# Encoder step: input rows loaded in two column halves, and the sums of squares for the band and fox RMS norms moved from GpSimd to VectorE with a pipelined normalise loop

A Trainium2 kernel in raw Bass, reviewed for correctness before it was run.

## The reference

~~~python
import jax, jax.numpy as jnp
from jax import lax
import numpy as np
D_MODEL = 2048
BATCH = 1
SEQ = 512
DEPTH = 1
DEC_BATCH = 1
DEC_SEQ = 64
PAST_LEN = 512
CHUNK = 64
HEAD_DIM = 128
D_A = D_MODEL // 2
N_BLOCKS_A = D_A // HEAD_DIM
H_B = D_MODEL // 4 // HEAD_DIM
H_C = D_MODEL // 4 // HEAD_DIM
D_B = H_B * HEAD_DIM
D_C = H_C * HEAD_DIM
D_MIX = D_A + D_B + D_C
CONV_W = 4
LRU_C = 8.0
N_PREV_CHUNKS = 8
BAND = N_PREV_CHUNKS * CHUNK
REL_CLIP = 256
N_REL = 2 * REL_CLIP + 1
D_FF = 4 * D_MODEL
D_IN = 2 * D_A + 3 * D_B + 3 * D_C + H_C
SPLITS = (D_A, 2 * D_A, 2 * D_A + D_B, 2 * D_A + 2 * D_B, 2 * D_A + 3 * D_B,
          2 * D_A + 3 * D_B + D_C, 2 * D_A + 3 * D_B + 2 * D_C, 2 * D_A + 3 * D_B + 3 * D_C)
ALPHA = (2 * DEPTH) ** 0.25
BETA = (8 * DEPTH) ** -0.25
Q_BLOCK = 128
SCALE = HEAD_DIM ** -0.5
LN_EPS = 1e-5
NEG = -1e30
kernel_name = "hybrid_streaming_encoder_step"
def _layer_norm(x, g, b):
    xf = x.astype(jnp.float32)
    mu = jnp.mean(xf, -1, keepdims=True)
    var = jnp.mean(jnp.square(xf - mu), -1, keepdims=True)
    return ((xf - mu) * lax.rsqrt(var + LN_EPS) * g + b).astype(x.dtype)
def _rms_norm(x, g):
    xf = x.astype(jnp.float32)
    return (xf * lax.rsqrt(jnp.mean(xf * xf, -1, keepdims=True) + LN_EPS) * g).astype(x.dtype)
def _project(x, w_in, b_forget):
    B, T = x.shape[:2]
    a_x, a_g, bq, bk, bv, cq, ck, cv, cf = jnp.split(jnp.einsum('btd,de->bte', x, w_in), SPLITS, axis=-1)
    heads = lambda t, n: t.reshape(B, T, n, HEAD_DIM)
    logf = jax.nn.log_sigmoid((cf + b_forget).astype(jnp.float32))
    return (a_x, a_g, heads(bq, H_B), heads(bk, H_B), heads(bv, H_B),
            heads(cq, H_C), heads(ck, H_C), heads(cv, H_C), logf)
def _lin_combine(c1, c2):
    a1, b1 = c1
    a2, b2 = c2
    return a1 * a2, a2 * b1 + b2
def _rglru(xa, conv_buf, h0, w_conv, b_conv, w_ra, b_ra, w_rx, b_rx, lam, reset_first):
    B, T, _ = xa.shape
    xe = jnp.concatenate([conv_buf.astype(xa.dtype), xa], axis=1)
    xc = b_conv + sum(w_conv[j] * xe[:, j:j + T] for j in range(CONV_W))
    xb = xc.reshape(B, T, N_BLOCKS_A, HEAD_DIM)
    r = jax.nn.sigmoid(jnp.einsum('btnd,nde->btne', xb, w_ra).reshape(B, T, D_A) + b_ra)
    i = jax.nn.sigmoid(jnp.einsum('btnd,nde->btne', xb, w_rx).reshape(B, T, D_A) + b_rx)
    log_a = -LRU_C * r.astype(jnp.float32) * jax.nn.softplus(-lam.astype(jnp.float32))
    a = jnp.exp(log_a)
    mult = jnp.sqrt(-jnp.expm1(2.0 * log_a))
    if reset_first:
        mult = mult.at[:, 0].set(1.0)
    u = mult * (i * xc).astype(jnp.float32)
    u = u.at[:, 0].add(a[:, 0] * h0.astype(jnp.float32))
    _, h = lax.associative_scan(_lin_combine, (a, u), axis=1)
    return h, xe[:, -(CONV_W - 1):], h[:, -1]
def _rel_bias(table, dist):
    return table[:, jnp.clip(dist, -REL_CLIP, REL_CLIP) + REL_CLIP].astype(jnp.float32)
def _band_prompt(q, k, v, rel_table):
    B, S = q.shape[:2]
    nc = S // CHUNK
    nk = (N_PREV_CHUNKS + 1) * CHUNK
    qc = q.reshape(B, nc, CHUNK, H_B, HEAD_DIM)
    pad = jnp.zeros((B, N_PREV_CHUNKS, CHUNK, H_B, HEAD_DIM), k.dtype)
    kp = jnp.concatenate([pad, k.reshape(B, nc, CHUNK, H_B, HEAD_DIM)], axis=1)
    vp = jnp.concatenate([pad, v.reshape(B, nc, CHUNK, H_B, HEAD_DIM)], axis=1)
    kband = jnp.concatenate([kp[:, j:j + nc] for j in range(N_PREV_CHUNKS + 1)], axis=2)
    vband = jnp.concatenate([vp[:, j:j + nc] for j in range(N_PREV_CHUNKS + 1)], axis=2)
    qi = jnp.arange(CHUNK)[:, None]
    km = jnp.arange(nk)[None, :]
    bias = _rel_bias(rel_table, BAND + qi - km)
    valid = (jnp.arange(nc)[:, None] * CHUNK - BAND + jnp.arange(nk)[None, :]) >= 0
    s = jnp.einsum('bnqhd,bnkhd->bnhqk', qc, kband).astype(jnp.float32) * SCALE + bias[None, None]
    s = jnp.where(valid[None, :, None, None, :], s, NEG)
    p = jax.nn.softmax(s, axis=-1).astype(v.dtype)
    o = jnp.einsum('bnhqk,bnkhd->bnqhd', p, vband)
    return o.reshape(B, S, D_B)
def _band_sample(q, k_new, v_new, k_cache, v_cache, rel_table):
    B, T = q.shape[:2]
    n_c = k_cache.shape[1]
    k = jnp.concatenate([k_cache.astype(k_new.dtype), k_new], axis=1)
    v = jnp.concatenate([v_cache.astype(v_new.dtype), v_new], axis=1)
    pos_k = jnp.concatenate([jnp.arange(n_c) - n_c, jnp.arange(T)])
    bias = _rel_bias(rel_table, jnp.arange(T)[:, None] - pos_k[None, :])
    s = jnp.einsum('bqhd,bkhd->bhqk', q, k).astype(jnp.float32) * SCALE + bias[None]
    p = jax.nn.softmax(s, axis=-1).astype(v.dtype)
    return jnp.einsum('bhqk,bkhd->bqhd', p, v).reshape(B, T, D_C)
def _fox_attend(q, fq, tq, k, v, fk, tk):
    s = jnp.einsum('bqhd,bkhd->bhqk', q, k).astype(jnp.float32) * SCALE
    s = s + (jnp.swapaxes(fq, 1, 2)[..., :, None] - jnp.swapaxes(fk, 1, 2)[..., None, :])
    s = jnp.where(tk[None, :] <= tq[:, None], s, NEG)
    p = jax.nn.softmax(s, axis=-1).astype(v.dtype)
    return jnp.einsum('bhqk,bkhd->bqhd', p, v)
def _fox_prompt(q, k, v, logf):
    B, S = q.shape[:2]
    F = jnp.cumsum(logf.astype(jnp.float32), axis=1)
    nb = S // Q_BLOCK
    qb = q.reshape(B, nb, Q_BLOCK, H_C, HEAD_DIM).transpose(1, 0, 2, 3, 4)
    fb = F.reshape(B, nb, Q_BLOCK, H_C).transpose(1, 0, 2, 3)
    tq = jnp.arange(S).reshape(nb, Q_BLOCK)
    tk = jnp.arange(S)
    o = lax.map(lambda blk: _fox_attend(blk[0], blk[1], blk[2], k, v, F, tk), (qb, fb, tq))
    return o.transpose(1, 0, 2, 3, 4).reshape(B, S, D_C)
def _fox_sample(q, k_new, v_new, logf_new, k_cache, v_cache, logf_cache):
    B, T = q.shape[:2]
    P = k_cache.shape[1]
    k = jnp.concatenate([k_cache.astype(k_new.dtype), k_new], axis=1)
    v = jnp.concatenate([v_cache.astype(v_new.dtype), v_new], axis=1)
    F = jnp.cumsum(jnp.concatenate([logf_cache.astype(jnp.float32), logf_new], axis=1), axis=1)
    o = _fox_attend(q, F[:, P:], P + jnp.arange(T), k, v, F, jnp.arange(P + T))
    return o.reshape(B, T, D_C)
def _finish_layer(x, y_a, y_b, y_c, g_mix, w_out, ln1_g, ln1_b, w_up, w_down, ln2_g, ln2_b):
    y = jnp.concatenate([_rms_norm(y_a, g_mix[:D_A]),
                         _rms_norm(y_b, g_mix[D_A:D_A + D_B]),
                         _rms_norm(y_c, g_mix[D_A + D_B:])], axis=-1)
    x = _layer_norm(ALPHA * x + jnp.einsum('btm,md->btd', y, w_out), ln1_g, ln1_b)
    hdn = jnp.square(jax.nn.relu(jnp.einsum('btd,df->btf', x, w_up)))
    return _layer_norm(ALPHA * x + jnp.einsum('btf,fd->btd', hdn, w_down), ln2_g, ln2_b)
def setup_inputs(seed: int = 0) -> dict:
    key = jax.random.key(seed)
    ks = jax.random.split(key, 32)
    f32 = jnp.float32
    nrm = lambda k, shape, s: jax.random.normal(k, shape, f32) * s
    band_rows = min(BAND, PAST_LEN)
    u = jax.random.uniform(ks[15], (DEPTH, D_A), f32, minval=0.9, maxval=0.999)
    a_base = u ** (1.0 / LRU_C)
    lru_lambda = jnp.log(a_base) - jnp.log1p(-a_base)
    return {
        "x_prompt": nrm(ks[0], (BATCH, SEQ, D_MODEL), 1.0),
        "x_sample": nrm(ks[1], (DEC_BATCH, DEC_SEQ, D_MODEL), 1.0),
        "state_conv": nrm(ks[2], (DEPTH, DEC_BATCH, CONV_W - 1, D_A), 1.0),
        "state_lru": nrm(ks[3], (DEPTH, DEC_BATCH, D_A), 0.5),
        "cache_band_k": nrm(ks[4], (DEPTH, DEC_BATCH, band_rows, H_B, HEAD_DIM), 1.0),
        "cache_band_v": nrm(ks[5], (DEPTH, DEC_BATCH, band_rows, H_B, HEAD_DIM), 1.0),
        "cache_fox_k": nrm(ks[6], (DEPTH, DEC_BATCH, PAST_LEN, H_C, HEAD_DIM), 1.0),
        "cache_fox_v": nrm(ks[7], (DEPTH, DEC_BATCH, PAST_LEN, H_C, HEAD_DIM), 1.0),
        "cache_fox_logf": jax.nn.log_sigmoid(nrm(ks[8], (DEPTH, DEC_BATCH, PAST_LEN, H_C), 1.0) + 4.0),
        "w_in": nrm(ks[9], (DEPTH, D_MODEL, D_IN), D_MODEL ** -0.5),
        "w_conv": nrm(ks[10], (DEPTH, CONV_W, D_A), CONV_W ** -0.5),
        "b_conv": nrm(ks[11], (DEPTH, D_A), 0.02),
        "w_rg_a": nrm(ks[12], (DEPTH, N_BLOCKS_A, HEAD_DIM, HEAD_DIM), HEAD_DIM ** -0.5),
        "b_rg_a": nrm(ks[13], (DEPTH, D_A), 0.02),
        "w_rg_x": nrm(ks[14], (DEPTH, N_BLOCKS_A, HEAD_DIM, HEAD_DIM), HEAD_DIM ** -0.5),
        "b_rg_x": nrm(ks[16], (DEPTH, D_A), 0.02),
        "lru_lambda": lru_lambda,
        "rel_bias": nrm(ks[17], (DEPTH, H_B, N_REL), 0.2),
        "b_forget": jax.random.uniform(ks[18], (DEPTH, H_C), f32, minval=2.0, maxval=6.0),
        "g_mix": 1.0 + nrm(ks[19], (DEPTH, D_MIX), 0.02),
        "w_out": nrm(ks[20], (DEPTH, D_MIX, D_MODEL), BETA * D_MIX ** -0.5),
        "ln1_g": 1.0 + nrm(ks[21], (DEPTH, D_MODEL), 0.02),
        "ln1_b": nrm(ks[22], (DEPTH, D_MODEL), 0.02),
        "w_up": nrm(ks[23], (DEPTH, D_MODEL, D_FF), D_MODEL ** -0.5),
        "w_down": nrm(ks[24], (DEPTH, D_FF, D_MODEL), BETA * D_FF ** -0.5),
        "ln2_g": 1.0 + nrm(ks[25], (DEPTH, D_MODEL), 0.02),
        "ln2_b": nrm(ks[26], (DEPTH, D_MODEL), 0.02),
    }
def reference(x_prompt, x_sample, state_conv, state_lru, cache_band_k, cache_band_v,
              cache_fox_k, cache_fox_v, cache_fox_logf, w_in, w_conv, b_conv, w_rg_a, b_rg_a,
              w_rg_x, b_rg_x, lru_lambda, rel_bias, b_forget, g_mix, w_out, ln1_g, ln1_b,
              w_up, w_down, ln2_g, ln2_b):
    xp, xs = x_prompt, x_sample
    Bp, S = xp.shape[:2]
    n_band_p = min(BAND, S)
    p_conv, p_lru, p_bk, p_bv, p_fk, p_fv, p_fl = [], [], [], [], [], [], []
    s_conv, s_lru, s_bk, s_bv, s_fk, s_fv, s_fl = [], [], [], [], [], [], []
    for l in range(DEPTH):
        lru_w = (w_conv[l], b_conv[l], w_rg_a[l], b_rg_a[l], w_rg_x[l], b_rg_x[l], lru_lambda[l])
        out_w = (g_mix[l], w_out[l], ln1_g[l], ln1_b[l], w_up[l], w_down[l], ln2_g[l], ln2_b[l])
        a_x, a_g, bq, bk, bv, cq, ck, cv, logf = _project(xp, w_in[l], b_forget[l])
        h, buf, h_last = _rglru(a_x, jnp.zeros((Bp, CONV_W - 1, D_A), xp.dtype),
                                jnp.zeros((Bp, D_A), jnp.float32), *lru_w, reset_first=True)
        y_a = h.astype(xp.dtype) * jax.nn.gelu(a_g)
        y_b = _band_prompt(bq, bk, bv, rel_bias[l])
        y_c = _fox_prompt(cq, ck, cv, logf)
        xp = _finish_layer(xp, y_a, y_b, y_c, *out_w)
        p_conv.append(buf)
        p_lru.append(h_last)
        p_bk.append(bk[:, S - n_band_p:])
        p_bv.append(bv[:, S - n_band_p:])
        p_fk.append(ck)
        p_fv.append(cv)
        p_fl.append(logf)
        a_x, a_g, bq, bk, bv, cq, ck, cv, logf = _project(xs, w_in[l], b_forget[l])
        h, buf, h_last = _rglru(a_x, state_conv[l], state_lru[l], *lru_w, reset_first=False)
        y_a = h.astype(xs.dtype) * jax.nn.gelu(a_g)
        y_b = _band_sample(bq, bk, bv, cache_band_k[l], cache_band_v[l], rel_bias[l])
        y_c = _fox_sample(cq, ck, cv, logf, cache_fox_k[l], cache_fox_v[l], cache_fox_logf[l])
        xs = _finish_layer(xs, y_a, y_b, y_c, *out_w)
        s_conv.append(buf)
        s_lru.append(h_last)
        s_bk.append(bk)
        s_bv.append(bv)
        s_fk.append(ck)
        s_fv.append(cv)
        s_fl.append(logf)
    st = lambda xs_list: jnp.stack(xs_list, axis=0)
    return (xp, xs,
            st(p_conv), st(p_lru), st(p_bk), st(p_bv), st(p_fk), st(p_fv), st(p_fl),
            st(s_conv), st(s_lru), st(s_bk), st(s_bv), st(s_fk), st(s_fv), st(s_fl))
_drawn_inputs = setup_inputs
def setup_inputs(seed=0):
    import zlib
    import numpy as np
    out = dict(_drawn_inputs(seed))
    spreads = {}
    factors = {'cache_fox_logf': 3.941,
     'b_rg_a': 8.0,
     'b_rg_x': 7.335,
     'g_mix': 6.185,
     'ln1_b': 2.686,
     'ln2_g': 2.724,
     'ln2_b': 2.899}
    for name, (base, spread) in spreads.items():
        noise = np.random.default_rng([zlib.crc32(name.encode()), seed]).standard_normal(out[name].shape)
        drawn = base * np.exp(spread * noise) if base else spread * noise
        out[name] = __import__('jax').numpy.asarray(drawn.astype(out[name].dtype))
    for name, factor in factors.items():
        out[name] = (out[name] * factor).astype(out[name].dtype)
    return out
~~~

## The kernel before

This version passed the check below.

Parts that the change does not touch are left out, as marked.

~~~python
import concourse.bass as bass
from concourse import mybir
from contextlib import ExitStack
F32, F32R = mybir.dt.float32, mybir.dt.float32r
ALU, ACT, AX = mybir.AluOpType, mybir.ActivationFunctionType, mybir.AxisListType
D, SEQ, DEC, PAST, HD, DA, DFF = 2048, 512, 64, 512, 128, 1024, 8192
TOK, HALF = SEQ + DEC, (SEQ + DEC) // 2
KT = D // 128
NA = DA // 128
NH = 4
CONV = 4
NREL, CLIP = 513, 256
D_IN = 2 * DA + 6 * NH * HD + NH
F_COL = D_IN - NH
ALPHA, SCALE, EPS, NEG = 2.0 ** 0.25, HD ** -0.5, 1e-5, -1e30
GELU0 = 0.7978845608028654
GELU1 = GELU0 * 0.044715
UK, UC = 8, 256
G_A = 0
G_B = G_A + 8
G_O1 = G_B + 12
G_O2 = G_O1 + 4
G_U0 = G_O2 + 4
G_D0 = G_U0 + 4
G_C = G_D0 + 4
N_CHUNK, FT = 8, 8
MID = N_CHUNK - 2
# ... lines 28 to 33 left out
C_C = C_D0 + 8
C_U7 = C_C + 12 * MID
C_D7 = C_U7 + 4
SHIFT = (8, -8)
TX = TOK + 2
TT = 5
XW = 584
CW = 580
S_AT = SEQ + CONV - 1
S_LEN = [128, 256, 384, SEQ, PAST + DEC]
S_OFF = [0, 128, 384, 768, 1280]
S_ALL = sum(S_LEN)
BW = 640
REV = BW - 1 - CLIP
EW = 768
def encoder_step(nc, x_prompt, x_sample, state_conv, state_lru, band_k, band_v, fox_k, fox_v, fox_logf,
# ... lines 50 to 54 left out
    with ctx:
        def sb(name, shape, dt=F32):
            return ctx.enter_context(nc.sbuf_tensor(name, shape, dt))
        def sem(name):
            return ctx.enter_context(nc.semaphore(name))
        class Region:
            def __init__(self):
                self.stack = ExitStack()
            def sb(self, name, shape, dt=F32):
                return self.stack.enter_context(nc.sbuf_tensor(name, shape, dt))
            def close(self):
                self.stack.close()
        RAW = [sb(f"raw{s}", [128, UK, UC]) for s in range(2)]
        WH = [sb(f"w_hi{s}", [128, UK, UC], F32R) for s in range(2)]
        WL = [sb(f"w_lo{s}", [128, UK, UC], F32R) for s in range(2)]
# ... lines 70 to 77 left out
        LROW = sb("last_rows", [64, 128])
# ... lines 79 to 81 left out
        LFT = sb("logf_rows", [128, 5, NH])
        FQ = sb("f_rows", [128, 5, NH])
        wb = sb("w_up_shift", [128, 2])
        alpha_b = sb("alpha_b", [128, KT])
        MV = sb("row_mean_var", [128, TT, 2])
        RST = sb("row_rstd", [128, TT])
        GM, L1G, L1B = (VT1[:, 16 * i:16 * i + 16] for i in range(3))
        WC, BC = VT1[:, 48:80], VT1[:, 80:88]
        H0, SC = VT2[:, 16:24], VT2[:, 24:48]
        r = Region()
        M = r.sb("band_bias", [128, NH, BW])
        r.close()
        r = Region()
        BF = r.sb("fox_bias", [128, S_ALL])
# ... lines 96 to 100 left out
        RT = [r.sb(f"relu{m}", [128, TOK]) for m in range(2)]
        RS = r.sb("rstd", [128, TOK])
        ST = r.sb("row_stats", [128, TT, 8, 6])
# ... lines 104 to 106 left out
        XL = r.sb("x_lo", [128, KT, TX], F32R)
# ... lines 108 to 112 left out
        ROW_S = r.sb("y_rows_s", [DEC, D])
        GR, BR = r.sb("ln2_g_rows", [128, D]), r.sb("ln2_b_rows", [128, D])
        r.close()
        R = sb("resid", [128, KT, TX])
        r = Region()
        XH = r.sb("x_hi", [128, KT, TOK], F32R)
        r.close()
        r = Region()
        YH = r.sb("y_hi", [128, KT, TOK], F32R)
# ... lines 122 to 126 left out
        ROWS = r.sb("y_rows", [128, 4, D])
# ... lines 128 to 130 left out
        S = r.sb("scores", [128, S_ALL])
        PT = r.sb("probs_t", [128, 4, SEQ])
        PTS = r.sb("probs_t_s", [128, 5, DEC])
# ... lines 134 to 136 left out
        XROW = r.sb("x_rows", [128, 4, D])
        VR1 = r.sb("vec_rows1", [96, 128])
        VR2 = r.sb("vec_rows2", [48, 128])
        CFL = r.sb("cache_logf", [128, 4, NH])
        r.close()
        r = Region()
        YF = r.sb("y_f32", [128, KT, TOK])
        r.close()
        r = Region()
        YL = r.sb("y_lo", [128, KT, TOK], F32R)
# ... lines 147 to 149 left out
        STG = r.sb("stage", [128, 2, TOK])
        GI = r.sb("gelu_in", [128, TOK])
        TH = r.sb("gelu_tanh", [128, TOK])
        GG = r.sb("gelu_gg", [128, TOK])
        FP = r.sb("f_cum_prompt", [NH, TOK])
        FS = r.sb("f_cum_sample", [NH, PAST + DEC])
        SSA = r.sb("ss_a", [128, TOK])
        r.close()
        ACC = sb("acc", [128, KT, TOK])
        r = Region()
        XROWS = r.sb("x_rows_s", [DEC, D])
        REL = r.sb("rel_table", [NH, NREL])
        EXT = r.sb("rel_reversed", [NH, EW])
        r.sb("x_lo_gap", [128, NA * XW - D - NREL - EW])
        ZT, ZA, ZB, ZC = (r.sb(n, [NH, TOK]) for n in ("z", "za", "zb", "zc"))
        CL = r.sb("cache_logf_t", [NH, PAST])
        LZ = r.sb("lz", [128, 4, NA])
        r.close()
        r = Region()
        XA = r.sb("conv_in", [128, NA, XW])
        XC, TR, TI, AA, T1, UX, HS = (r.sb(n, [128, CW]) for n in ("xc", "tr", "ti", "a", "t1", "u", "h"))
        WRA, WRX = (r.sb(n, [128, HD]) for n in ("w_ra", "w_rx"))
        r.close()
        r = Region()
        QF, KF, VF = ([r.sb(f"{n}{i}", [128, TOK]) for i in range(2)] for n in "qkv")
        KC = r.sb("kc", [128, 4, HD])
        VC = [r.sb(f"vc{i}", [128, 4, HD]) for i in range(2)]
        FB = r.sb("f_all", [128, SEQ + PAST + DEC])
        KCT = r.sb("kct", [128, PAST])
        VT, KTM = ([r.sb(f"{n}t{i}", [128, 5, HD]) for i in range(2)] for n in "vk")
# ... lines 180 to 182 left out
        NQ = [NQ0, NQ1, NQ2]
        r.close()
        r = Region()
        HHI = r.sb("h_hi", [128, FT, TOK], F32R)
        HLO = r.sb("h_lo", [128, FT, TOK], F32R)
        r.close()
        sb("region_h", [128, KT * TOK])
        PS = ctx.enter_context(nc.psum_tensor("psum", [128, 8, 512], F32))
        PSF = PS[:, :, :].rearrange("p b c -> p (b c)")
        QS = nc.dram_tensor("qkv_scratch", [6 * NH, 128, TOK], F32).ap()
        EXD = nc.dram_tensor("rel_reversed_dram", [NH, EW], F32).ap()
        FD = nc.dram_tensor("f_dram", [NH, SEQ + PAST + DEC], F32).ap()
        REP = nc.dram_tensor("rel_repeated", [NH, 128, EW], F32).ap()
        raw_in = [sem(f"raw_in{s}") for s in range(2)]
        hi_done, lo_done = sem("hi_done"), sem("lo_done")
        unit_done = sem("unit_done")
        m0_done = sem("m0_done")
        ev = [sem(f"evacuated{m}") for m in range(2)]
        x_in, vec_in, cf_clear = sem("x_in"), sem("vec_in"), sem("cf_clear")
        const_done, vec_t, vec_done = sem("const_done"), sem("vec_t"), sem("vec_done")
        xt_done, xh_done, xl_done = sem("xt_done"), sem("xh_done"), sem("xl_done")
        rel_in, ext_done, ext_out, rep_out = sem("rel_in"), sem("ext_done"), sem("ext_out"), sem("rep_out")
        m_in, m_done, pool_m = sem("m_in"), sem("m_done"), sem("pool_m")
        act_c, dve_c, pool_c = sem("act_chain"), sem("dve_chain"), sem("pool_chain")
        z_abs, z_exp, z_u, z_ln, z_fwd = sem("z_abs"), sem("z_exp"), sem("z_u"), sem("z_ln"), sem("z_fwd")
        f_done, ft_done, ftc_done = sem("f_done"), sem("ft_done"), sem("ftc_done")
        xa_init, last_a = sem("xa_init"), sem("last_a")
        gw_in, conv_done, gate_done = sem("gate_w_in"), sem("conv_done"), sem("gate_done")
        a_done, ti_done, th_done, gi_done = sem("a_done"), sem("ti_done"), sem("th_done"), sem("gi_done")
        a2_done, m2_done, sq_done, sq_fix = sem("a2_done"), sem("m2_done"), sem("sq_done"), sem("sq_fix")
        scan_done, y_done, ss_done = sem("scan_done"), sem("y_done"), sem("ss_done")
        stg_done = sem("stg_done")
        stg_out = [sem(f"stg_out{m}") for m in range(2)]
        r_alpha, r_init = sem("r_alpha"), sem("r_init")
# ... lines 217 to 222 left out
        pv_done, yv = sem("pv_done"), sem("yv")
        ysq, yss, y_mm, y_sd, y_rs, y_g = (sem(n) for n in ("ysq", "yss", "y_mm", "y_sd", "y_rs", "y_g"))
        yh_done, y_ready = sem("yh_done"), sem("y_ready")
        r_done = sem("r_done")
        x1h_done, acc_init, x1_ready = sem("x1h_done"), sem("acc_init"), sem("x1_ready")
# ... lines 228 to 291 left out
        def lo(dve, G, s):
            dve.wait_ge(hi_done, G * 2 + (s + 2))
            dve.tensor_tensor(WL[s][:, :, :], RAW[s][:, :, :], WH[s][:, :, :].bitcast(F32),
                              ALU.subtract).then_inc(lo_done, 1)
        def products(pe, m, s, k, kk, X, Y, first, final, to=None):
            to = m if to is None else to
            a, b = WH[s][:, k, 128 * m:128 * m + 128], WL[s][:, k, 128 * m:128 * m + 128]
            last_mm = None
            for n, (w, x) in enumerate(((a, X), (a, Y), (b, X))):
                for h, c in ((0, HALF), (1, X.shape[-1] - HALF)):
                    last_mm = pe.matmul(PS[:, 2 * to + h, 0:c], w, x[:, kk, HALF * h:HALF * h + c],
                                        start=(first and n == 0), stop=(final and n == 2))
            return last_mm
        def group(pe, G, frees, X, Y, after_a=None):
            for s in range(2):
                pe.wait_ge(lo_done, G * 2 + (s + 3))
                for m in range(2):
# ... lines 309 to 315 left out
                    elif s == 1:
                        mm.then_inc(m0_done, 1)
                if s == 0 and after_a is not None:
                    after_a()
        def narrow(pe, G, s, C, X, Y, k0, ready=None, at=0):
            pe.wait_ge(lo_done, G * 2 + (s + 3))
            for m in range(2):
                pe.wait_ge(*free(m, C))
                for k in range(UK):
                    if ready is not None and s == 0 and m == 0:
                        pe.wait_ge(ready, at + (k + 1))
                    mm = products(pe, m, s, k, k0 + k, X, Y, k == 0, k == UK - 1)
                mm.then_inc(unit_done if m else m0_done, 1)
        block = ctx.enter_context(nc.Block())
        @block.sync
        def _(sp):
            for t in range(4):
                sp.dma_start(XROW[:, t, :], x_prompt[128 * t:128 * t + 128, :]).then_inc(x_in, 16)
            sp.dma_start(XROWS[:, :], x_sample).then_inc(x_in, 16)
            sp.wait_ge(cf_clear, 1)
            with nc.allow_non_contiguous_dma(reason="4 columns"):
                sp.dma_start(raw_f[:, :, 0:NH], w_f).then_inc(raw_in[1], 16)
            with sp.Fori(0, 20) as i:
                load_group(sp, i, [w_view["in"][:, UK * s:UK * s + UK, bass.ds(i * UC, UC)] for s in range(2)])
            load_group(sp, G_O1, [w_view["out"][:, 0:UK, UC * s:UC * s + UC] for s in range(2)])
            for m in range(2):
                sp.wait_ge(stg_out[m], 16 * 13)
            sp.wait_ge(ss_done, NA)
            sp.wait_ge(last_a, 2 * (CONV - 1))
            sp.wait_ge(fd_out, 32)
            def load_heads(q, it, kc, vc):
                for par in range(2):
                    hc = it * 2 + (4 * q + par)
                    h = it * 2 + par
                    sp.wait_ge(pv_done, hc + 1)
                    for dst, n in ((QF, 0), (KF, 1), (VF, 2)):
                        sp.dma_start(dst[par][:, :], one_dram(QS, h + NH * (3 * q + n))).then_inc(att_in[par], 16)
                    sp.dma_start(VC[par][:, :, :], cache_head(vc, h)).then_inc(att_in[par], 16)
                    sp.wait_ge(tp, hc * 4 + 1)
                    sp.dma_start(KC[:, :, :], cache_head(kc, h)).then_inc(att_in[par], 16)
                    x = it * 2 + (4 * q + par + 2)
                    rows, x = (slice(0, UK), x) if not isinstance(x, int) or x < 8 else (slice(UK, 2 * UK), x - 8)
                    load(sp, hc + (2 * G_O1 + 3), par, w_view["out"][:, rows, bass.ds(x * UC, UC)])
                    if q:
# ... lines 360 to 385 left out
            for done_, n, t in ((row_yp, 1, 0), (row_y, 1, 2), (row_yp, 2, 1), (row_y, 2, 3), (row_y, 3, 4)):
                sp.wait_ge(done_, n)
                dst, src = (y_prompt[128 * t:128 * t + 128, :], ROWS[:, t, :]) if t < 4 else (y_sample, ROW_S[:, :])
                sp.dma_start(dst, src).then_inc(out_rows, 16)
            sp.wait_ge(out_rows, 16 * TT)
            sp.wait_ge(stores, 16 * 6)
# ... lines 392 to 394 left out
        def _(act):
# ... lines 396 to 399 left out
            for dst, at, src in rows:
                v = src.rearrange("a (t p) -> (a t) p", p=128)
                act.dma_start(dst[at:at + v.shape[0], :], v).then_inc(vec_in, 16)
            act.dma_start(CFL[:, :, :], fox_logf.rearrange("(j p) h -> p j h", p=128)).then_inc(vec_in, 16)
            with nc.allow_non_contiguous_dma(reason="4 numbers"):
                act.dma_start(tiny[0:NH, 0:1], b_forget.rearrange("a h -> h a")).then_inc(vec_in, 16)
            for k in range(KT):
                act.wait_ge(xt_done, k + 1)
# ... lines 408 to 441 left out
            with act.Fori(0, 4) as i:
                hi(act, i + (G_A + 5), 0)
                for m in range(2):
                    act.wait_ge(*done(m, i + (G_A + 4), 1, i + (G_A + 4)))
                    act.activation(halves(one(YF, i * 2 + m)), pair(m), ACT.Copy).then_inc(ev[m], 1)
                hi(act, i + (G_A + 5), 1)
            act.wait_ge(ft_done, 1)
# ... lines 449 to 493 left out
            for k in range(KT):
                act.activation(R[:, k, 0:TOK], XL[:, k, 0:TOK].bitcast(F32), ACT.Copy, scale=ALPHA).then_inc(r_alpha, 1)
                if 0 <= k - 2 < NA:
                    act.wait_ge(r_init, k - 1)
                    act.wait_ge(ya_done, k - 1)
                    act.activation(YH[:, k - 2, :], YF[:, k - 2, :], ACT.Copy).then_inc(yh_done, 1)
            act.wait_ge(r_init, KT)
            def head(q, it, par, out_k, out_v, new_k, new_v):
# ... lines 502 to 508 left out
                def new_rows():
# ... lines 510 to 515 left out
                    for dst, src in ((cache_head(out_k, h), KTM[par][:, 0:4, :]), (cache_head(out_v, h), VT[par][:, 0:4, :]),
                                     (row_head(new_k, h), KTM[par][0:DEC, 4, :]), (row_head(new_v, h), VT[par][0:DEC, 4, :])):
                        act.dma_start(dst, src).then_inc(kv_out[par], 16)
                def exp(i):
                    n = DEC if i == 4 else 128
                    act.wait_ge(mx, hc * 5 + (i + 1))
                    act.activation(tile_s(i, n), tile_s(i, n), ACT.Exp, bias=small[0:n, i, 0:1],
                                   accum_out=small[0:n, i, 1:2]).then_inc(ex, 1)
                def copy_pt(i):
                    act.wait_ge(pt, hc * 5 + (i + 1))
                    b = 6 + i % 2
                    if i < 4:
                        act.activation(PT[:, 0:i + 1, 128 * i:128 * i + 128],
                                       PS[:, b, 0:128 * (i + 1)].rearrange("p (j c) -> p j c", c=128), ACT.Copy).then_inc(ptc, 1)
                    else:
                        act.activation(PTS[:, 0:4, :], PS[:, b, 0:4 * DEC].rearrange("p (j c) -> p j c", c=DEC), ACT.Copy)
                        act.activation(PTS[0:DEC, 4, :], PS[0:DEC, b, 4 * DEC:5 * DEC], ACT.Copy).then_inc(ptc, 1)
# ... lines 533 to 536 left out
                    exp(i)
                for i in range(5):
                    copy_pt(i)
                act.wait_ge(pv_done, hc + 3)
                act.activation(one(YF, h + (NA + NH * q)), PSF[:, 2048:2048 + TOK], ACT.Copy).then_inc(yv, 1)
                hi(act, it + (G_O1 + 1 + 2 * q), par)
            with act.Fori(0, 2) as it:
                for par in range(2):
                    head(0, it, par, p_bk, p_bv, s_bk, s_bv)
            with act.Fori(0, 2) as it:
                for par in range(2):
                    head(1, it, par, p_fk, p_fv, s_fk, s_fv)
            act.wait_ge(yv, 9)
            act.wait_ge(mx, 40)
            for t in range(8):
                if t >= 2:
                    act.wait_ge(yss, t - 1)
                act.activation((Q2, Q3)[t % 2][:, :], YF[:, NA + t, :], ACT.Square).then_inc(ysq, 1)
            for q, n in enumerate((Q0, Q1)):
                act.wait_ge(y_mm, q + 1)
                act.activation(halves(n[:, :]), PS[:, 2 + 2 * q:4 + 2 * q, 0:HALF], ACT.Sqrt, bias=eps[:, :],
                               scale=1.0 / (NH * HD)).then_inc(y_sd, 1)
            for k in range(NA, KT):
                act.wait_ge(y_g, k - NA + 1)
                act.activation(YH[:, k, :], YF[:, k, :], ACT.Copy).then_inc(yh_done, 1)
            act.wait_ge(last_t, 1)
            act.activation(LROW[:, :], PS[0:64, 6, 0:128], ACT.Copy).then_inc(last_c, 1)
            act.wait_ge(last_c, 1)
            for at, dst in ((0, p_conv), (24, s_conv), (48, p_lru), (56, s_lru)):
                v = dst.rearrange("a (t p) -> (a t) p", p=128)
                act.dma_start(v, LROW[at:at + v.shape[0], :]).then_inc(stores, 16)
            with act.Fori(0, 4) as j:
                for s in range(2):
# ... lines 570 to 574 left out
            for k in range(KT):
                act.wait_ge(ln_xc, k + 1)
                act.activation(X1H[:, k, 0:TOK], R[:, k, 0:TOK], ACT.Identity, scale=L1G[:, k:k + 1]).then_inc(x1h_done, 1)
                if k >= 3:
                    act.wait_ge(ln_ss, k - 2)
                act.activation(NQ[k % 3][:, :], R[:, k, 0:TOK], ACT.Square).then_inc(ln_sq, 1)
                if k == 11:
                    hi(act, G_U0 + 1, 0)
# ... lines 583 to 624 left out
            def rows_copy(u):
                c = slice(UC * u, UC * u + UC)
                for q, (dst, src) in enumerate(((ROWS[:, 0:2, c], PS[:, 4, :].rearrange("p (q c) -> p q c", q=2)),
                                                (ROWS[:, 2:4, c], PS[:, 5, :].rearrange("p (q c) -> p q c", q=2)),
                                                (ROW_S[:, c], PS[0:DEC, 6, 0:UC]))):
                    act.wait_ge(rows_t, 3 * u + q + 1)
                    act.activation(dst, src, ACT.Copy).then_inc(rows_c, 1)
            for u in range(8):
                if u < 6:
# ... lines 634 to 645 left out
        def _(dve):
# ... lines 647 to 654 left out
            for k in range(KT):
                dve.wait_ge(xh_done, k + 1)
                dve.tensor_tensor(XL[:, k, 0:TOK], PSF[:, 1024 * (k % 4):1024 * (k % 4) + TOK], XH[:, k, :].bitcast(F32),
                                  ALU.subtract).then_inc(xl_done, 1)
            dve.wait_ge(hi_done, 1)
            dve.tensor_tensor(WL[1][:, :, :], RAW[1][:, :, :], WH[1][:, :, :].bitcast(F32), ALU.subtract).then_inc(lo_done, 1)
            lo(dve, 0, 0)
            dve.wait_ge(vec_done, 2)
# ... lines 663 to 668 left out
            for z, e, u, ln, out in cases:
                dve.tensor_scalar(u, e, 1.0, None, ALU.add).then_inc(z_u, 1)
            dve.wait_ge(z_ln, 2)
            for z, e, u, ln, out in cases:
# ... lines 673 to 694 left out
            with dve.Fori(0, NA) as i:
# ... lines 696 to 702 left out
                j = CONV - 1
                dve.scalar_tensor_tensor(XC[:, :], xa[:, j:j + CW], tap(j), XC[:, :], ALU.mult, ALU.add).then_inc(conv_done, 1)
                lo(dve, i + (G_B + 1), 0)
                dve.wait_ge(ti_done, i + 1)
                chain(dve.scalar_tensor_tensor(UX[:, :], TI[:, :], 1.0, XC[:, :], ALU.add, ALU.mult))
                dve.wait_ge(a2_done, i + 1)
                dve.scalar_tensor_tensor(T1[:, :], HS[:, :], 1.0, T1[:, :], ALU.add, ALU.mult).then_inc(m2_done, 1)
                dve.wait_ge(th_done, i + 1)
                dve.scalar_tensor_tensor(GG[:, :], TH[:, :], 1.0, g, ALU.add, ALU.mult)
# ... lines 712 to 724 left out
            for k in range(NA):
                dve.scalar_tensor_tensor(YF[:, k, :], YF[:, k, :], GM[:, k:k + 1], SSA[:, :], ALU.mult, ALU.mult).then_inc(ya_done, 1)
            with dve.Fori(10, 12) as i:
                for s in range(2):
                    lo(dve, i + (G_B + 1), s)
            for k in range(KT):
                dve.wait_ge(r_alpha, k + 1)
                dve.scalar_tensor_tensor(R[:, k, 0:TOK], XH[:, k, :].bitcast(F32), ALPHA, R[:, k, 0:TOK], ALU.mult, ALU.add).then_inc(r_init, 1)
                if 0 <= k - 2 < NA:
                    dve.wait_ge(yh_done, k - 1)
                    dve.tensor_tensor(YL[:, k - 2, :], YF[:, k - 2, :], YH[:, k - 2, :].bitcast(F32), ALU.subtract).then_inc(y_ready, 1)
            dve.wait_ge(r_init, KT)
            dve.wait_ge(m_done, 1)
            def head(q, it, par):
# ... lines 739 to 741 left out
                def score(i):
# ... lines 743 to 747 left out
                    else:
                        at = 0 if i == 4 else 512 - 128 * i
                        bias = one(M, h)[0:n, at:at + S_LEN[i]]
                    src = PSF[0:n, 2048:2048 + TOK] if i == 4 else PS[:, 2 + i % 2, 0:S_LEN[i]]
                    chain(dve.scalar_tensor_tensor(tile_s(i, n), src, SCALE, bias, ALU.mult, ALU.add))
                    dve.tensor_reduce(small[0:n, i, 0:1], tile_s(i, n), AX.X, ALU.max, negate=True).then_inc(mx, 1)
                def normalise(i):
                    n = DEC if i == 4 else 128
                    dve.wait_ge(ex, hc * 5 + (i + 1))
                    chain(dve.reciprocal(small[0:n, i, 2:3], small[0:n, i, 1:2]))
                    dve.tensor_scalar(tile_s(i, n), tile_s(i, n), small[0:n, i, 2:3], None, ALU.mult).then_inc(pn, 1)
                def project(m):
                    G, C = it + (G_O1 + 2 * q), it * 2 + (C_O1 + 4 * q + par)
                    dve.wait_ge(*done(m, G, par, C))
                    t = halves(one(R, hc * 2 + m)[:, 0:TOK])
                    dve.tensor_tensor(t, pair(0), t, ALU.add).then_inc(ev[0], 1)
                score(0)
                score(1)
                score(2)
                normalise(0)
                score(3)
                normalise(1)
                score(4)
                project(0)
                for i in range(2, 5):
                    normalise(i)
                project(1)
                lo(dve, it + (G_O1 + 1 + 2 * q), par)
                if par == 1:
                    chain.leave()
            for q in range(2):
                with dve.Fori(0, 2) as it:
                    for par in range(2):
                        head(q, it, par)
            for q, n in enumerate((Q0, Q1)):
                dve.wait_ge(y_sd, q + 1)
                chain(dve.reciprocal(n[:, :], n[:, :]))
                for t in range(NH):
                    k = NA + NH * q + t
                    dve.scalar_tensor_tensor(YF[:, k, :], YF[:, k, :], GM[:, k:k + 1], n[:, :], ALU.mult, ALU.mult).then_inc(y_g, 1)
                    dve.wait_ge(yh_done, k + 1)
                    dve.tensor_tensor(YL[:, k, :], YF[:, k, :], YH[:, k, :].bitcast(F32), ALU.subtract).then_inc(y_ready, 1)
            def add_tile(T, t, m, G, s, C):
                dve.wait_ge(*done(m, G, s, C))
                at = halves(one(T, t)[:, 0:TOK])
                dve.tensor_tensor(at, pair(m), at, ALU.add).then_inc(ev[m], 1)
            with dve.Fori(0, 4) as j:
                for s in range(2):
                    for m in range(2):
                        add_tile(R, j * 4 + (2 * s + m), m, j + G_O2, s, j * 2 + (C_O2 + s))
                    lo(dve, j + (G_O2 + 1), s)
            dve.wait_ge(b_hi, 2)
            for c in range(2):
                dve.tensor_tensor(X1L[:, :, TOK + c], L1B, X1H[:, :, TOK + c].bitcast(F32), ALU.subtract)
            def x1_lo(k):
                dve.wait_ge(x1h_done, k + 1)
                dve.wait_ge(ln_sq, k + 1)
                dve.scalar_tensor_tensor(X1L[:, k, 0:TOK], R[:, k, 0:TOK], L1G[:, k:k + 1], X1H[:, k, 0:TOK].bitcast(F32),
                                         ALU.mult, ALU.subtract).then_inc(x1_ready, 1)
            dve.wait_ge(ln_mm1, 1)
            for m in range(2):
                dve.wait_ge(ev[m], C_U0 + 1 + SHIFT[m])
            for k in range(KT + 2):
                if k < KT:
                    t = halves(R[:, k, 0:TOK])
                    dve.scalar_tensor_tensor(t, pair(2), -1.0 / D, t, ALU.mult, ALU.add).then_inc(ln_xc, 1)
                if k >= 2:
                    x1_lo(k - 2)
# ... lines 816 to 825 left out
            def relu_lo(m, t, count):
                dve.wait_ge(hh_done, count + 1)
                dve.tensor_tensor(one(HLO, t), RT[m][:, :], one(HHI, t).bitcast(F32), ALU.subtract).then_inc(h_ready, 1)
            for j in range(4):
                if j:
                    lo(dve, G_U0 + j + 1, 0)
                else:
                    lo(dve, G_U0 + 1, 1)
                    dve.wait_ge(ln_sd, 1)
                    dve.reciprocal(RS[:, :], ND[:, :]).then_inc(ln_rs, 1)
                    dve.wait_ge(ln_rs, 1)
                for m in range(2):
# ... lines 838 to 889 left out
            dve.reciprocal(RST[:, 0:4], RST[:, 0:4])
            dve.reciprocal(RST[0:DEC, 4:5], RST[0:DEC, 4:5]).then_inc(row_rs, 1)
            dve.wait_ge(row_rs, 1)
            gain(1).then_inc(row_g, 1)
            for t in range(2, TT):
                chain(gain(t))
                n = n_rows(t)
                dve.scalar_tensor_tensor(rows(t), rows(t), RST[0:n, t:t + 1], BR[0:n, :], ALU.mult, ALU.add).then_inc(row_y, 1)
        @block.gpsimd
        def _(pool):
            chain = Chain(pool, pool_c)
            pool.memset(raw_f, 0.0).then_inc(cf_clear, 1)
            chain(pool.memset(ident[:, :], 0.0))
            pool.affine_select(out=ident[:, :], in_=ident[:, :], compare_op=ALU.not_equal, fill=1.0, base=0,
# ... lines 904 to 934 left out
            with pool.Fori(0, NA) as i:
# ... lines 936 to 954 left out
                settle(pool)
                pool.tensor_tensor(SSA[:, :], SSA[:, :], GI[:, :], ALU.add).then_inc(ss_done, 1)
                pool.wait_ge(ss_done, i + 1)
                chain.leave()
            pool.dma_start(FD[:, 0:SEQ], FP[:, 0:SEQ]).then_inc(fd_out, 16)
            pool.dma_start(FD[:, SEQ:], FS[:, :]).then_inc(fd_out, 16)
            pool.wait_ge(ftc_done, 2)
            for h in range(NH):
                pool.wait_ge(fb_in, 16 * (h + 1))
                for i in range(5):
                    n = DEC if i == 4 else 128
                    src = FB[0:n, SEQ:SEQ + PAST + DEC] if i == 4 else FB[:, 0:S_LEN[i]]
                    at = BF[0:n, S_OFF[i]:S_OFF[i] + S_LEN[i]]
                    diag = BF[0:n, S_OFF[i] + S_LEN[i] - n:S_OFF[i] + S_LEN[i]]
                    pool.wait_ge(mx, 5 * (h + NH - 1) + (i + 1 if h else 5))
                    chain(pool.tensor_scalar(at, src, -1.0, FQ[0:n, i, h:h + 1], ALU.mult, ALU.add))
                    pool.affine_select(out=diag, in_=diag, compare_op=ALU.is_ge, fill=NEG, base=0,
                                       pattern=[[-1, n]], channel_multiplier=1).then_inc(bf_done, 1)
            for t in range(8):
                n = (Q0, Q1)[t // 4]
                pool.wait_ge(ysq, t + 1)
                if t % 4 == 0:
                    pool.tensor_copy(n[:, :], (Q2, Q3)[t % 2][:, :]).then_inc(yss, 1)
                else:
                    pool.tensor_tensor(n[:, :], n[:, :], (Q2, Q3)[t % 2][:, :], ALU.add).then_inc(yss, 1)
                pool.wait_ge(yss, t + 1)
            pool.wait_ge(pv_done, 10)
            for k in range(KT):
                pool.wait_ge(ev[k % 2], C_O2 + k // 2 + 2 + SHIFT[k % 2])
                if k == 0:
                    pool.tensor_copy(NS[:, :], R[:, 0, 0:TOK]).then_inc(ln_sum, 1)
                else:
                    pool.tensor_tensor(NS[:, :], NS[:, :], R[:, k, 0:TOK], ALU.add).then_inc(ln_sum, 1)
                pool.wait_ge(ln_sum, k + 1)
            pool.wait_ge(ln_mm1, 1)
            for k in range(KT):
                pool.wait_ge(ln_sq, k + 1)
                if k == 0:
                    pool.tensor_copy(NS[:, :], NQ[0][:, :]).then_inc(ln_ss, 1)
                else:
                    pool.tensor_tensor(NS[:, :], NS[:, :], NQ[k % 3][:, :], ALU.add).then_inc(ln_ss, 1)
                pool.wait_ge(ln_ss, k + 1)
            def times_gain(k):
                pool.wait_ge(x1_ready, k + 1)
                chain(pool.tensor_tensor(ACC[:, k, :], X1H[:, k, 0:TOK].bitcast(F32), X1L[:, k, 0:TOK].bitcast(F32), ALU.add))
            for k in range(3):
                times_gain(k)
            pool.wait_ge(ln_rs, 1)
            for k in range(KT):
                pool.tensor_tensor(ACC[:, k, :], ACC[:, k, :], RS[:, :], ALU.mult).then_inc(acc_mul, 1)
                if k + 3 < KT:
                    times_gain(k + 3)
            pool.wait_ge(unit_done, 2 * G_D7 + 2)
            pool.dma_start(GR[:, :], ln2_g.to_broadcast([128, D])).then_inc(gb_in, 16)
            pool.dma_start(BR[:, :], ln2_b.to_broadcast([128, D])).then_inc(gb_in, 16)
            pool.wait_ge(gb_in, 32)
            for t in range(2):
                pool.wait_ge(row_g2, t + 1)
                pool.tensor_tensor(ROWS[:, t, :], ROWS[:, t, :], BR[:, :], ALU.add).then_inc(row_yp, 1)
        @block.tensor
        def _(pe):
            pe.wait_ge(const_done, 3)
            pe.wait_ge(x_in, 80)
            for k in range(KT):
                if k >= 4:
                    pe.wait_ge(xl_done, k - 3)
                b = 2 * (k % 4)
                for t in range(4):
                    pe.transpose(PS[:, b, 128 * t:128 * t + 128], XROW[:, t, 128 * k:128 * k + 128], ident[:, :])
                pe.transpose(PS[:, b + 1, 0:DEC], XROWS[:, 128 * k:128 * k + 128], ident[0:DEC, 0:DEC]).then_inc(xt_done, 1)
            pe.wait_ge(vec_in, 16 * 12)
            pe.wait_ge(xl_done, KT)
            pe.transpose(PS[:, 4, 0:96], VR1[:, :], ident[0:96, 0:96])
            pe.transpose(PS[:, 5, 0:48], VR2[:, :], ident[0:48, 0:48])
            for j in range(4):
                t = pe.transpose(PS[0:NH, 6, 128 * j:128 * j + 128], CFL[:, j, :], ident[:, :])
            t.then_inc(vec_t, 1)
            pe.wait_ge(lo_done, 2)
            n = 0
            for w, x in ((wh_f, XH), (wh_f, XL), (wl_f, XH)):
# ... lines 1035 to 1048 left out
            pe.wait_ge(ftc_done, 2)
            with pe.Fori(0, NA) as i:
                def gates():
                    pe.wait_ge(gw_in, i * 32 + 32)
# ... lines 1053 to 1061 left out
            with pe.Fori(NA, 10) as i:
                plain(i)
            pe.wait_ge(ss_done, NA)
            for h in range(2):
                mm = pe.matmul(PS[:, 4 + h, 0:HALF], ones[:, :], SSA[:, HALF * h:HALF * h + HALF], start=True, stop=True)
# ... lines 1067 to 1070 left out
            def head(q, it, par):
                hc = it * 2 + (4 * q + par)
                def unit(m, k0, k1):
# ... lines 1074 to 1077 left out
                    for k in range(k0, k1):
                        if m == 0:
                            pe.wait_ge(y_ready, k + 1)
                        mm = products(pe, m, par, k, k, YH, YL, k == 0, k == UK - 1, to=0)
                    if k1 == UK:
                        mm.then_inc(unit_done if m else m0_done, 1)
                def transposes(b, src):
                    for j in range(4):
# ... lines 1086 to 1128 left out
                unit(1, 6, 8)
                pe.wait_ge(ptc, hc * 5 + 5)
                for j in range(4):
                    pe.matmul(PS[:, 4, 128 * j:SEQ], VT[par][:, j, :], PT[:, j, 128 * j:SEQ], start=(j == 0), stop=(j == 3))
                for j in range(4):
                    pe.matmul(PS[:, 5, 0:DEC], VC[par][:, j, :], PTS[:, j, :], start=(j == 0), stop=False)
                pe.matmul(PS[:, 5, 0:DEC], VT[par][0:DEC, 4, :], PTS[0:DEC, 4, :], start=False, stop=True).then_inc(pv_done, 1)
            for q in range(2):
                with pe.Fori(0, 2) as it:
                    for par in range(2):
                        head(q, it, par)
            pe.wait_ge(last_a, 2 * (CONV - 1))
            pe.transpose(PS[0:64, 6, 0:128], last[:, :], ident[:, :]).then_inc(last_t, 1)
            pe.wait_ge(yv, 9)
            for q, n in enumerate((Q0, Q1)):
                pe.wait_ge(yss, 4 * q + 4)
                for h in range(2):
                    mm = pe.matmul(PS[:, 2 + 2 * q + h, 0:HALF], ones[:, :], n[:, HALF * h:HALF * h + HALF], start=True, stop=True)
                mm.then_inc(y_mm, 1)
            pe.wait_ge(y_sd, 2)
            with pe.Fori(0, 4) as j:
                for s in range(2):
                    narrow(pe, j + G_O2, s, j * 2 + (C_O2 + s), YH, YL, UK, ready=y_ready, at=UK)
            pe.wait_ge(ln_sum, KT)
            for h in range(2):
                mm = pe.matmul(PS[:, 4 + h, 0:HALF], ones[:, :], NS[:, HALF * h:HALF * h + HALF], start=True, stop=True)
            mm.then_inc(ln_mm1, 1)
            for s in range(2):
                pe.wait_ge(lo_done, G_U0 * 2 + (s + 3))
                for k in range(UK):
                    kk = UK * s + k
                    pe.wait_ge(x1_ready, kk + 1)
                    for m in range(2):
                        if kk == 0:
                            pe.wait_ge(*free(m, C_U0))
                        mm = products(pe, m, s, k, kk, X1H, X1L, kk == 0, kk == KT - 1)
                        if kk == KT - 1 and m == 0:
                            mm.then_inc(m0_done, 1)
                mm.then_inc(unit_done, 1)
            for s in range(2):
                pe.wait_ge(lo_done, (G_U0 + 1) * 2 + (s + 3))
                for m in range(2):
                    if s == 0 and m == 1:
                        pe.wait_ge(ln_sd, 1)
                    for k in range(UK):
                        kk = UK * s + k
                        mm = products(pe, m, s, k, kk, X1H, X1L, kk == 0, kk == KT - 1, to=m + 2)
                        if kk == 3 and m == 0:
                            pe.wait_ge(ln_ss, KT)
                            for h in range(2):
# ... lines 1179 to 1216 left out
_INS = ["x_prompt", "x_sample", "state_conv", "state_lru", "cache_band_k", "cache_band_v", "cache_fox_k", "cache_fox_v",
        "cache_fox_logf", "w_in", "w_conv", "b_conv", "w_rg_a", "b_rg_a", "w_rg_x", "b_rg_x", "lru_lambda", "rel_bias",
        "b_forget", "g_mix", "w_out", "ln1_g", "ln1_b", "w_up", "w_down", "ln2_g", "ln2_b"]
_IN_SHAPES = {
# ... lines 1221 to 1226 left out
_OUTS = [((SEQ, D), (1, SEQ, D)), ((DEC, D), (1, DEC, D)),
# ... lines 1228 to 1231 left out
def kernel(**inputs):
# ... lines 1233 to 1237 left out
    for name in _INS:
        a = _np.ascontiguousarray(inputs[name]).reshape(_IN_SHAPES[name])
        arrays[f"in_{name}"] = a
        args.append(nc.dram_tensor(f"in_{name}", a.shape, F32, kind="ExternalInput").ap())
    for i, (shape, _) in enumerate(_OUTS):
        args.append(nc.dram_tensor(f"out_{i}", shape, F32, kind="ExternalOutput").ap())
# ... lines 1244 to 1247 left out
~~~

## The change

The first transposes should start once half of the input columns have landed, so the row loads are split into two column halves, each with its own completion semaphore. The sums of squares for the two attention branches leave GpSimd. ScalarE writes the first square of each branch straight into the accumulator, and VectorE adds the other three. The normalise loop is skewed by one tile, so VectorE scales tile `k` while ScalarE rounds tile `k-1` to its high part.

~~~diff
--- before.py
+++ after.py
@@ -197,9 +197,10 @@
         hi_done, lo_done = sem("hi_done"), sem("lo_done")
         unit_done = sem("unit_done")
         m0_done = sem("m0_done")
         ev = [sem(f"evacuated{m}") for m in range(2)]
-        x_in, vec_in, cf_clear = sem("x_in"), sem("vec_in"), sem("cf_clear")
+        x_in = [sem(f"x_in{p}") for p in range(2)]
+        vec_in, cf_clear = sem("vec_in"), sem("cf_clear")
         const_done, vec_t, vec_done = sem("const_done"), sem("vec_t"), sem("vec_done")
         xt_done, xh_done, xl_done = sem("xt_done"), sem("xh_done"), sem("xl_done")
         rel_in, ext_done, ext_out, rep_out = sem("rel_in"), sem("ext_done"), sem("ext_out"), sem("rep_out")
         m_in, m_done, pool_m = sem("m_in"), sem("m_done"), sem("pool_m")
@@ -328,11 +329,13 @@
                 mm.then_inc(unit_done if m else m0_done, 1)
         block = ctx.enter_context(nc.Block())
         @block.sync
         def _(sp):
-            for t in range(4):
-                sp.dma_start(XROW[:, t, :], x_prompt[128 * t:128 * t + 128, :]).then_inc(x_in, 16)
-            sp.dma_start(XROWS[:, :], x_sample).then_inc(x_in, 16)
+            for p in range(2):
+                c = slice(D // 2 * p, D // 2 * (p + 1))
+                for t in range(4):
+                    sp.dma_start(XROW[:, t, c], x_prompt[128 * t:128 * t + 128, c]).then_inc(x_in[p], 16)
+                sp.dma_start(XROWS[:, c], x_sample[:, c]).then_inc(x_in[p], 16)
             sp.wait_ge(cf_clear, 1)
             with nc.allow_non_contiguous_dma(reason="4 columns"):
                 sp.dma_start(raw_f[:, :, 0:NH], w_f).then_inc(raw_in[1], 16)
             with sp.Fori(0, 20) as i:
@@ -548,11 +551,13 @@
                     head(1, it, par, p_fk, p_fv, s_fk, s_fv)
             act.wait_ge(yv, 9)
             act.wait_ge(mx, 40)
             for t in range(8):
-                if t >= 2:
-                    act.wait_ge(yss, t - 1)
-                act.activation((Q2, Q3)[t % 2][:, :], YF[:, NA + t, :], ACT.Square).then_inc(ysq, 1)
+                a = t - t // NH - 1
+                if t % NH and a >= 2:
+                    act.wait_ge(yss, a - 1)
+                dst = (Q2, Q3)[a % 2] if t % NH else (Q0, Q1)[t // NH]
+                act.activation(dst[:, :], YF[:, NA + t, :], ACT.Square).then_inc(ysq, 1)
             for q, n in enumerate((Q0, Q1)):
                 act.wait_ge(y_mm, q + 1)
                 act.activation(halves(n[:, :]), PS[:, 2 + 2 * q:4 + 2 * q, 0:HALF], ACT.Sqrt, bias=eps[:, :],
                                scale=1.0 / (NH * HD)).then_inc(y_sd, 1)
@@ -778,16 +783,26 @@
             for q in range(2):
                 with dve.Fori(0, 2) as it:
                     for par in range(2):
                         head(q, it, par)
-            for q, n in enumerate((Q0, Q1)):
-                dve.wait_ge(y_sd, q + 1)
-                chain(dve.reciprocal(n[:, :], n[:, :]))
-                for t in range(NH):
-                    k = NA + NH * q + t
-                    dve.scalar_tensor_tensor(YF[:, k, :], YF[:, k, :], GM[:, k:k + 1], n[:, :], ALU.mult, ALU.mult).then_inc(y_g, 1)
-                    dve.wait_ge(yh_done, k + 1)
-                    dve.tensor_tensor(YL[:, k, :], YF[:, k, :], YH[:, k, :].bitcast(F32), ALU.subtract).then_inc(y_ready, 1)
+            for t in range(8):
+                if t % NH:
+                    a, n = t - t // NH - 1, (Q0, Q1)[t // NH]
+                    dve.wait_ge(ysq, t + 1)
+                    dve.tensor_tensor(n[:, :], n[:, :], (Q2, Q3)[a % 2][:, :], ALU.add).then_inc(yss, 1)
+                    dve.wait_ge(yss, a + 1)
+            def y_lo(k):
+                dve.wait_ge(yh_done, k + 1)
+                dve.tensor_tensor(YL[:, k, :], YF[:, k, :], YH[:, k, :].bitcast(F32), ALU.subtract).then_inc(y_ready, 1)
+            for k in range(NA, KT):
+                q, n = (k - NA) // NH, (Q0, Q1)[(k - NA) // NH]
+                if (k - NA) % NH == 0:
+                    dve.wait_ge(y_sd, q + 1)
+                    chain(dve.reciprocal(n[:, :], n[:, :]))
+                dve.scalar_tensor_tensor(YF[:, k, :], YF[:, k, :], GM[:, k:k + 1], n[:, :], ALU.mult, ALU.mult).then_inc(y_g, 1)
+                if k > NA:
+                    y_lo(k - 1)
+            y_lo(KT - 1)
             def add_tile(T, t, m, G, s, C):
                 dve.wait_ge(*done(m, G, s, C))
                 at = halves(one(T, t)[:, 0:TOK])
                 dve.tensor_tensor(at, pair(m), at, ALU.add).then_inc(ev[m], 1)
@@ -969,16 +984,8 @@
                     pool.wait_ge(mx, 5 * (h + NH - 1) + (i + 1 if h else 5))
                     chain(pool.tensor_scalar(at, src, -1.0, FQ[0:n, i, h:h + 1], ALU.mult, ALU.add))
                     pool.affine_select(out=diag, in_=diag, compare_op=ALU.is_ge, fill=NEG, base=0,
                                        pattern=[[-1, n]], channel_multiplier=1).then_inc(bf_done, 1)
-            for t in range(8):
-                n = (Q0, Q1)[t // 4]
-                pool.wait_ge(ysq, t + 1)
-                if t % 4 == 0:
-                    pool.tensor_copy(n[:, :], (Q2, Q3)[t % 2][:, :]).then_inc(yss, 1)
-                else:
-                    pool.tensor_tensor(n[:, :], n[:, :], (Q2, Q3)[t % 2][:, :], ALU.add).then_inc(yss, 1)
-                pool.wait_ge(yss, t + 1)
             pool.wait_ge(pv_done, 10)
             for k in range(KT):
                 pool.wait_ge(ev[k % 2], C_O2 + k // 2 + 2 + SHIFT[k % 2])
                 if k == 0:
@@ -1013,10 +1020,11 @@
                 pool.tensor_tensor(ROWS[:, t, :], ROWS[:, t, :], BR[:, :], ALU.add).then_inc(row_yp, 1)
         @block.tensor
         def _(pe):
             pe.wait_ge(const_done, 3)
-            pe.wait_ge(x_in, 80)
             for k in range(KT):
+                if k % (KT // 2) == 0:
+                    pe.wait_ge(x_in[k // (KT // 2)], 80)
                 if k >= 4:
                     pe.wait_ge(xl_done, k - 3)
                 b = 2 * (k % 4)
                 for t in range(4):
@@ -1140,9 +1148,9 @@
             pe.wait_ge(last_a, 2 * (CONV - 1))
             pe.transpose(PS[0:64, 6, 0:128], last[:, :], ident[:, :]).then_inc(last_t, 1)
             pe.wait_ge(yv, 9)
             for q, n in enumerate((Q0, Q1)):
-                pe.wait_ge(yss, 4 * q + 4)
+                pe.wait_ge(yss, (NH - 1) * (q + 1))
                 for h in range(2):
                     mm = pe.matmul(PS[:, 2 + 2 * q + h, 0:HALF], ones[:, :], n[:, HALF * h:HALF * h + HALF], start=True, stop=True)
                 mm.then_inc(y_mm, 1)
             pe.wait_ge(y_sd, 2)
~~~

## The check

The check is the build for the chip, then a run in the instruction-level simulator with its race detector on. The run must end, and the outputs must be finite and agree with the reference within bounds. The ways it can end:

A. it passes
B. a data race: two accesses to the same memory (SBUF, PSUM or DRAM) that nothing orders, a PSUM bank conflict among them
C. a semaphore race: a wait that different increments can meet, or an increment or clear that is not ordered with a wait and can change what the wait sees
D. deadlock or hang: instructions wait on each other for ever, whether the build finds the cycle, the simulator stops, or the run times out
E. NaN or inf turns up in an output or on the way
F. wrong values: finite, but they differ from the reference by more than the check allows
G. a read of memory that was never written or still holds another tile's data, or an access out of bounds
H. the build refuses the kernel: no space, an operand or instruction that the hardware rules do not allow, or a check of the builder such as low-precision accumulation
I. the chip stops the program with an error

## The review, before the run

**Accumulators Q0 and Q1, staging Q2 and Q3.** The index is `a = t - t // NH - 1`. For t = 1, 2, 3, 5, 6, 7 it gives 0, 1, 2, 3, 4, 5, and t = 0 and 4 go to Q0 and Q1. ScalarE increments `ysq` eight times.
- VectorE waits `ysq >= t + 1` before each add. At t = 1 the value 2 covers both Q0 and Q2. At t = 5 the value 6 covers both Q1 and Q3.
- `yss` now reaches 6 instead of 8. ScalarE reuses Q2 at a = 2 after `yss >= 1`, Q3 at a = 3 after 2, Q2 at a = 4 after 3 and Q3 at a = 5 after 4. Each value is exactly the add that last read that buffer.
- VectorE's chained adds into `n` are separated by `dve.wait_ge(yss, a + 1)`, so the same-engine read after write is closed.
- TensorE waits `(NH - 1) * (q + 1)`, which is 3 then 6: the last adds into Q0 and Q1.

**New first writer of Q0 and Q1.** This place deserves the least trust. GpSimd used to write them first; now ScalarE does, and their declaration is not shown. They probably overlay buffers that the attention heads use.
- ScalarE passes `act.wait_ge(yv, 9)`, which follows its own wait on the final `pv_done`, so TensorE's reads of the head buffers are finished.
- It also passes `act.wait_ge(mx, 40)`. The last fox scores consume GpSimd's bias tiles, so GpSimd's reads of `FB` should be behind that too, provided the unshown wait on `bf_done` is there.
- Q2 and Q3 were already written by ScalarE behind the same two waits.

**Later use of Q0 and Q1.** TensorE reads, `y_mm` releases the ScalarE `Sqrt`, and `y_sd` releases the VectorE reciprocal, which `chain` fences. PSUM banks 2 to 5 keep their former waits: `yv` 9 before the matmuls and `y_sd` 2 before the next projection.

**Skewed normalise loop.** `y_g` is incremented eight times and ScalarE waits `k - NA + 1`. `y_lo(k - 1)` waits `yh_done >= k`, and `yh_done` already stands at 8 from the first half, so the count is right.
- VectorE issues the scale for `k` before it waits for tile `k - 1`, so there is no cycle. At k = 12 it waits `y_sd >= 2`, which needs only work issued earlier.
- `y_lo(KT - 1)` drains the last tile, and `y_ready` still ends at 16 in tile order for `narrow`.
- The in-place write of `YF[:, k, :]` comes after ScalarE's square read it, because VectorE has already waited `ysq >= 8`.

**Deadlock.** VectorE finishes its heads, then waits on squares. ScalarE's squares wait only on finished heads and on earlier adds. TensorE waits on adds, ScalarE on TensorE, and VectorE on `y_sd` only after all six adds.

**GpSimd after the removal.** It goes to `pv_done >= 10` and then `ev[k % 2]`. The first such value comes from VectorE's `add_tile`, which follows the whole normalise loop, so writing `NS` is still ordered after every use of Q0 to Q3.

**Input loads.** Each half issues five DMAs of 16 on its own `x_in[p]`, so 80 is the full count and no partial total can meet it.
- TensorE waits at k = 0 and k = 8. Tiles 0 to 7 read columns 0 to 1023 and tiles 8 to 15 the rest.
- While tiles 0 to 7 are transposed, the second half lands at disjoint bytes of each row. The same holds for `XROWS`.
- Anything that later reuses these buffers must follow all 16 transposes, which now include both waits.
- The last DMA dimension stays contiguous at 4 KiB.
- A remaining use of `x_in` as a single semaphore in unshown lines would break the build; no shown line has one.

**Numerics and rules.** The squares are added in the same order in fp32. VectorE operands are all full-height SBUF tiles with the same start partition. One extra semaphore counts against the 256 on the core that the Trainium skill's overview gives, of which some are reserved.

Chances: A 91%, B 3%, C 1%, D 1%, E 0.5%, F 1%, G 1%, H 1%, I 0.5%.

Forecast: A

## The result

The version passed the check.

## Which parts matter

Each of these was run through the same check:

- the change without its part at lines 782 to 789 (from `for q, n in enumerate((Q0, Q1)):`) of the kernel before: deadlocked ("DeadlockException: Deadlock detected! / simulate(): machine quiescent with 46 timeline(s) still parked — deadlock: /   core 0 I-1341: parked on SemWait { wait: SyncWait { sync_type: semaphore, id: 179, ant_name: Some("yss"), wait_mode: sem_ge_imm, wait_value: Some(1), wait_reg: None }, receive_overhead_ns: 8 }")

## Why

The check passed, with the race detector on. Most of the risk lies in the semaphore `yss`, whose increments moved from GpSimd to VectorE and whose final count fell from 8 to 6.

**Who feeds `yss`.** The one run with a part left out bears on this directly. Without the VectorE part, the adds are gone from VectorE while GpSimd's loop is removed too, so no shown instruction increments `yss`.
- The run stopped with a wait on `yss` for value 1. With the VectorE part gone, the one shown wait for that value is ScalarE's `act.wait_ge(yss, a - 1)` at t = 3, where a = 2. TensorE's first wait on `yss` is for 3.
- ScalarE's eight squares stand before its `Sqrt`, so it never reaches `y_sd`. VectorE, still holding its old loop there, needs `y_sd` at 1 first.
- So the VectorE adds are the producer that the new ScalarE and TensorE waits depend on.

**Counts.** Squares at t = 0 and 4 go to Q0 and Q1. The other six have a = 0 to 5 and alternate between Q2 and Q3.
- ScalarE reuses a staging buffer at a = 2, 3, 4, 5 after `yss` 1, 2, 3, 4. Each value is the add that read that buffer last. One less would let a square land on a buffer still being read (not run).
- TensorE waits `(NH - 1) * (q + 1)`, that is 3 and 6. The old `4 * q + 4` would ask for 4 and 8, and 8 never comes (not run).

**Read after write on VectorE.** Successive adds of one branch read and write the same `n`. `dve.wait_ge(yss, a + 1)` holds each add until the one before has completed. The Trainium skill's VectorE page reports that the drain between two Vector instructions does not by itself make a same-engine read after write safe, and that a semaphore does.

**First write to Q0 and Q1.** ScalarE now makes it, behind `act.wait_ge(yv, 9)` and `act.wait_ge(mx, 40)`. These also guarded its first writes to Q2 and Q3 before the change. The placement of Q0 to Q3 is in omitted lines, so the clean run with the race detector on, rather than a printed line, is the evidence that no unordered access to those bytes remained.

**Skewed normalise loop.** VectorE issues the scale of tile `k`, with its `y_g` increment, before `y_lo(k - 1)` waits for `yh_done` at `k`. ScalarE needs only `y_g` at `k - NA` to round tile `k - 1`, and that was given one trip earlier. `yh_done` stands at 8 on entry, so the absolute counts fit. `y_lo(KT - 1)` after the loop brings `y_ready` to 16. Without it `narrow` would wait for 16 for ever (not run).

**Input halves.** Each `x_in[p]` receives five increments of 16, so 80 is its full total. TensorE takes the first wait at k = 0 and the second at k = 8, and tile 8 starts at column 1024. One shared semaphore with waits at 80 and 160 would have been unsafe: second-half completions could help fill the first 80 (not run).

The evidence does not show whether any of this made the kernel faster.

## On a chip

The pass shows order and values under the simulator; it says nothing of the time gained by the split loads or the skewed loop on a chip, and nothing shown measures that. ScalarE's `Sqrt` and `Square` results depend on the chip's activation tables, whose generous error budget for sqrt is given in the Trainium skill's ScalarE page, though the change leaves the `Sqrt` as it was.

## The review in hindsight

The forecast of A was right. The deciding step was listing a = 0 to 5 against `yss` with real numbers: the reuse waits 1 to 4 on ScalarE, the waits 3 and 6 on TensorE, and the final total of 6. The run with the VectorE adds left out confirms that these adds are what frees ScalarE's wait for value 1.

The check that `yh_done` already stands at 8 when the skewed loop starts, and that the last `y_lo` drains it, was also needed and correct. The review rightly gave least trust to the new first writer of Q0 and Q1. It argued that place from ScalarE's two waits and by comparison with Q2 and Q3; the placement of the buffers is in omitted lines and could not be read, so the argument could not be completed from the printed code.

## What to carry to other kernels

When a producer loop moves to another engine and its number of increments changes, list every increment and every wait of that semaphore with real numbers, on all engines. Here, leaving out the new producer parked a wait for the value 1. When one load is split so that a consumer can start early, give each part its own semaphore and wait for its full total, because an intermediate DMA count does not say which bytes have landed.
